# A change to a kernel

A Trainium2 kernel in raw Bass. Each change is traced through the code before it is run; then its result is given, and at the end why.

## The reference

~~~python
import jax, jax.numpy as jnp
from jax import lax
import numpy as np
D_MODEL = 1024
BATCH = 1
SEQ = 1024
DEPTH = 1
DEC_BATCH = 8
DEC_SEQ = 1
PAST_LEN = 4096
PAGE_SIZE = 128
N_HEADS = 8
HEAD_DIM = 64
ATT_DIM = N_HEADS * HEAD_DIM
CONV_DIM = D_MODEL - ATT_DIM
CONV_GROUPS = 8
CONV_WIDTH = 3
Q_BLOCK = 128
EPS = 1e-6
SB_BIAS_INIT = -8.0
PROJ_WIDTHS = (CONV_DIM, CONV_DIM, CONV_DIM, CONV_DIM, ATT_DIM, ATT_DIM, ATT_DIM, ATT_DIM)
PROJ_DIM = 4 * CONV_DIM + 4 * ATT_DIM
kernel_name = "hymba_shortconv_stickbreaking_decode_step"
def _rmsnorm(x, g):
    xf = x.astype(jnp.float32)
    y = xf * lax.rsqrt(jnp.mean(xf * xf, axis=-1, keepdims=True) + EPS)
    return (y * g.astype(jnp.float32)).astype(x.dtype)
def _split_points():
    pts, acc = [], 0
    for w in PROJ_WIDTHS[:-1]:
        acc += w
        pts.append(acc)
    return pts
def _stick_breaking(q, k, v, b_sb, q_pos, k_pos):
    z = jnp.einsum('bqhd,bkhd->bhqk', q, k).astype(jnp.float32) * (HEAD_DIM ** -0.5)
    z = z + b_sb.astype(jnp.float32)[None, :, None, None]
    mask = k_pos[None, :] < q_pos[:, None]
    log_keep = jnp.where(mask, jax.nn.log_sigmoid(-z), 0.0)
    after = lax.cumsum(log_keep, axis=3, reverse=True) - log_keep
    a = jnp.where(mask, jnp.exp(jax.nn.log_sigmoid(z) + after), 0.0)
    return jnp.einsum('bhqk,bkhd->bqhd', a.astype(v.dtype), v)
def _prompt_attend(q, k, v, b_sb):
    B, S, H, Dh = q.shape
    nb = S // Q_BLOCK
    qb = q.reshape(B, nb, Q_BLOCK, H, Dh).transpose(1, 0, 2, 3, 4)
    k_pos = jnp.arange(S, dtype=jnp.int32)
    def block(args):
        q_blk, i = args
        q_pos = i * Q_BLOCK + jnp.arange(Q_BLOCK, dtype=jnp.int32)
        return _stick_breaking(q_blk, k, v, b_sb, q_pos, k_pos)
    o = lax.map(block, (qb, jnp.arange(nb, dtype=jnp.int32)))
    return o.transpose(1, 0, 2, 3, 4).reshape(B, S, H, Dh)
def _sample_attend(q, k, v, b_sb, pool_k, pool_v, page_table):
    Bd, L, H, Dh = q.shape
    past = page_table.shape[1] * pool_k.shape[1]
    past_k = pool_k[page_table].reshape(Bd, past, H, Dh)
    past_v = pool_v[page_table].reshape(Bd, past, H, Dh)
    kk = jnp.concatenate([past_k, k], axis=1)
    vv = jnp.concatenate([past_v, v], axis=1)
    q_pos = past + jnp.arange(L, dtype=jnp.int32)
    k_pos = jnp.arange(past + L, dtype=jnp.int32)
    return _stick_breaking(q, kk, vv, b_sb, q_pos, k_pos)
def _mixer_layer(x, c, conv_prev, attend, w_ada, b_ada, g_pre, w_in, conv_w,
                 g_conv, b_sb, g_attn, w_out, g_post):
    Bsz, L, _ = x.shape
    shift, scale, gate = jnp.split(jax.nn.silu(c) @ w_ada + b_ada, 3, axis=-1)
    h = _rmsnorm(x, g_pre) * (1 + scale[:, None]) + shift[:, None]
    p = h @ w_in
    hc, bc, cc, gc, q, k, v, ga = jnp.split(p, _split_points(), axis=-1)
    u = cc * hc
    u_pad = jnp.concatenate([conv_prev.astype(u.dtype), u], axis=1)
    conv_y = sum(conv_w[i] * u_pad[:, i:i + L] for i in range(CONV_WIDTH))
    new_conv = u_pad[:, L:]
    ya = _rmsnorm(bc * conv_y, g_conv) * jax.nn.silu(gc)
    q = q.reshape(Bsz, L, N_HEADS, HEAD_DIM)
    k = k.reshape(Bsz, L, N_HEADS, HEAD_DIM)
    v = v.reshape(Bsz, L, N_HEADS, HEAD_DIM)
    o = attend(q, k, v, b_sb).reshape(Bsz, L, ATT_DIM)
    yb = _rmsnorm(o, g_attn) * jax.nn.silu(ga)
    m = jnp.concatenate([ya, yb], axis=-1) @ w_out
    y = x + gate[:, None] * _rmsnorm(m, g_post)
    return y, k, v, new_conv
def setup_inputs(seed: int = 0) -> dict:
    key = jax.random.key(seed)
    ks = jax.random.split(key, 20)
    n_pages = PAST_LEN // PAGE_SIZE
    n_used = DEC_BATCH * n_pages
    n_pool = n_used + max(1, n_used // 4)
    f32 = jnp.float32
    D = D_MODEL
    page_table = jax.random.permutation(ks[0], n_pool)[:n_used].reshape(DEC_BATCH, n_pages).astype(jnp.int32)
    return {
        "x_prompt": jax.random.normal(ks[1], (BATCH, SEQ, D), f32),
        "x_sample": jax.random.normal(ks[2], (DEC_BATCH, DEC_SEQ, D), f32),
        "c_prompt": jax.random.normal(ks[3], (BATCH, D), f32),
        "c_sample": jax.random.normal(ks[4], (DEC_BATCH, D), f32),
        "cache_k": jax.random.normal(ks[5], (DEPTH, n_pool, PAGE_SIZE, N_HEADS, HEAD_DIM), f32),
        "cache_v": jax.random.normal(ks[6], (DEPTH, n_pool, PAGE_SIZE, N_HEADS, HEAD_DIM), f32),
        "state_conv": jax.random.normal(ks[7], (DEPTH, DEC_BATCH, CONV_WIDTH - 1, CONV_DIM), f32),
        "page_table": page_table,
        "w_ada": jax.random.normal(ks[8], (DEPTH, D, 3 * D), f32) * (0.5 * D ** -0.5),
        "b_ada": jax.random.normal(ks[9], (DEPTH, 3 * D), f32) * 0.02,
        "g_pre": 1.0 + 0.01 * jax.random.normal(ks[10], (DEPTH, D), f32),
        "w_in": jax.random.normal(ks[11], (DEPTH, D, PROJ_DIM), f32) * D ** -0.5,
        "conv_w": jax.random.normal(ks[12], (DEPTH, CONV_WIDTH, CONV_DIM), f32) * CONV_WIDTH ** -0.5,
        "g_conv": 1.0 + 0.01 * jax.random.normal(ks[13], (DEPTH, CONV_DIM), f32),
        "b_sb": SB_BIAS_INIT + 0.1 * jax.random.normal(ks[17], (DEPTH, N_HEADS), f32),
        "g_attn": 1.0 + 0.01 * jax.random.normal(ks[14], (DEPTH, ATT_DIM), f32),
        "w_out": jax.random.normal(ks[15], (DEPTH, CONV_DIM + ATT_DIM, D), f32) * (CONV_DIM + ATT_DIM) ** -0.5,
        "g_post": 1.0 + 0.01 * jax.random.normal(ks[16], (DEPTH, D), f32),
    }
def reference(x_prompt, x_sample, c_prompt, c_sample, cache_k, cache_v, state_conv,
              page_table, w_ada, b_ada, g_pre, w_in, conv_w, g_conv, b_sb, g_attn, w_out, g_post):
    xp, xs = x_prompt, x_sample
    kp_l, vp_l, cp_l, ks_l, vs_l, cs_l = [], [], [], [], [], []
    for l in range(DEPTH):
        weights = (w_ada[l], b_ada[l], g_pre[l], w_in[l], conv_w[l], g_conv[l],
                   b_sb[l], g_attn[l], w_out[l], g_post[l])
        conv0 = jnp.zeros((xp.shape[0], CONV_WIDTH - 1, CONV_DIM), xp.dtype)
        xp, kp, vp, cp = _mixer_layer(xp, c_prompt, conv0, _prompt_attend, *weights)
        pool_k, pool_v = cache_k[l], cache_v[l]
        attend_s = lambda q, k, v, b, pk=pool_k, pv=pool_v: _sample_attend(q, k, v, b, pk, pv, page_table)
        xs, ksn, vsn, csn = _mixer_layer(xs, c_sample, state_conv[l], attend_s, *weights)
        kp_l.append(kp); vp_l.append(vp); cp_l.append(cp)
        ks_l.append(ksn); vs_l.append(vsn); cs_l.append(csn)
    return (xp, xs, jnp.stack(kp_l), jnp.stack(vp_l), jnp.stack(cp_l),
            jnp.stack(ks_l), jnp.stack(vs_l), jnp.stack(cs_l))
_drawn_inputs = setup_inputs
def setup_inputs(seed=0):
    import zlib
    import numpy as np
    out = dict(_drawn_inputs(seed))
    spreads = {}
    factors = {'g_pre': 4.568, 'g_conv': 8.0, 'b_sb': 7.991, 'g_attn': 8.0, 'g_post': 8.0}
    for name, (base, spread) in spreads.items():
        noise = np.random.default_rng([zlib.crc32(name.encode()), seed]).standard_normal(out[name].shape)
        drawn = base * np.exp(spread * noise) if base else spread * noise
        out[name] = __import__('jax').numpy.asarray(drawn.astype(out[name].dtype))
    for name, factor in factors.items():
        out[name] = (out[name] * factor).astype(out[name].dtype)
    return out
~~~

## The kernel

This version passes the check below. Parts that the changes do not touch are left out, as marked.

~~~python
from contextlib import ExitStack
import concourse.bass as bass
from concourse import mybir
F32 = mybir.dt.float32
BF16 = mybir.dt.bfloat16
I32 = mybir.dt.int32
ALU = mybir.AluOpType
ACT = mybir.ActivationFunctionType
AX_X = mybir.AxisListType.X
P = 128
D = 1024
KT = D // P
SEQ = 1024
TT = SEQ // P
NB = 8
NT = SEQ + NB
NTP = SEQ + 32
CH = NT // 3
HALF = 512
GROUPS = HALF // P
HD = 64
NH = 8
QC = 512
PAGES = 32
NPAIR = PAGES // 2
EPS = 1e-6
CLAMP = 40.0
# ... lines 28 to 31 left out
Q_, K_, V_, GC_, GA_, HC_, CC_, BC_ = range(8)
PART = [4, 5, 6, 3, 7, 0, 2, 1]
PJ = 24
# ... lines 35 to 52 left out
def stick_breaking_mixer(nc, x_prompt, x_sample, c_prompt, c_sample, cache_k, cache_v, state_conv,
# ... lines 54 to 57 left out
    with ctx:
# ... lines 59 to 61 left out
        def sem(name):
            return ctx.enter_context(nc.semaphore(name))
        hT = sb("hT", [P, KT, NTP])
        xy = sb("xy", [P, TT, D])
        ring = sb("ring", [P, 8192])
        wsl = sb("wsl", [P, 4, KT, P])
        qz = sb("qz", [P, 2, SEQ])
        kT = sb("kT", [P, NT])
        vN = sb("vN", [P, TT, P])
        gcb = sb("gcb", [P, NT])
        gab = sb("gab", [P, NT])
        hcb = sb("hcb", [P, NT])
        ub = sb("ub", [P, 2 + NT])
        bcb = sb("bcb", [P, NT])
        tmp = sb("tmp", [P, NT])
        oT = sb("oT", [P, SEQ])
        ssa = sb("ssa", [P, SEQ])
# ... lines 79 to 87 left out
        zb = sb("zb", [P, NH * PAGES])
# ... lines 89 to 99 left out
        e32 = sb("e32", [P, 32])
# ... lines 101 to 107 left out
        gp = sb("gp", [P, D])
        rows = sb("rows", [64, D])
        pages = sb("pages", [1, NB * PAGES], I32)
        stT = sb("stT", [P, GROUPS, NB, 2])
        mods = sb("mods", [P, 2 * KT, 9])
# ... lines 113 to 117 left out
        ada_slot = [ring[:, 4096 * i:4096 * (i + 1)].rearrange("p (k c) -> p k c", k=KT) for i in range(2)]
        yT = xy
        kN = oT[:, :].rearrange("p (t c) -> p t c", t=TT)
        qsel = om
        gps = rows[0:NB, :]
# ... lines 123 to 129 stand in the diff
        v_full = [sem(f"v_full{i}") for i in range(4)]; v_used = sem("v_used")
        pool_const = sem("pool_const"); dve_const = sem("dve_const")
        c_w = sem("c_w"); c_act = sem("c_act"); c_silu = sem("c_silu")
# ... lines 133 to 136 left out
        xT_act = sem("xT_act"); xT_dve = sem("xT_dve"); xT_sdve = sem("xT_sdve")
        ada_ps = sem("ada_ps"); ada_copied = sem("ada_copied")
        mod_ps = sem("mod_ps"); h_ready = sem("h_ready")
        qs_ps = sem("qs_ps"); qs_copied = sem("qs_copied")
        gate_ps = sem("gate_ps"); gate_copied = sem("gate_copied")
        step_dve = sem("step_dve")
        pj_full = sem("pj_full"); pj_free = sem("pj_free")
# ... lines 144 to 148 left out
        a_ready = sem("a_ready"); pv_done = sem("pv_done")
        o_free = sem("o_free")
        prod_ready = sem("prod_ready"); red_done = sem("red_done")
# ... lines 152 to 158 stand in the diff
        kout = sem("kout"); vout = sem("vout"); out_done = sem("out_done")
        wo_full = sem("wo_full"); xr_full = [sem(f"xr_full{i}") for i in range(4)]
        e_w = sem("e_w"); e_exp = sem("e_exp"); e_dve = sem("e_dve"); e_ysT = sem("e_ysT")
# ... lines 162 to 165 left out
        y_out = [sem(f"y_out{i}") for i in range(2)]
        xs = bcb[0:NB, 0:D]
        cnat = gcb[0:9, 0:D]
# ... lines 169 to 176 stand in the diff
            return (gcb if t % 2 else gab)[:, 0:D]
        def mm_(t):
            return (hcb if t % 2 else bcb)[:, 0:D]
        def yo(t):
            return (ub if t % 2 else oT)[:, 0:D]
        def tmp_s(b, k):
# ... lines 183 to 189 stand in the diff
                with eng.Fori(1, GROUPS - 1) as g:
                    body(g, False, False)
                body(GROUPS - 1, False, True)
            else:
                with eng.Fori(1, GROUPS) as g:
                    body(g, False, False)
        block = ctx.enter_context(nc.Block())
        @block.sync
# ... lines 198 to 205 stand in the diff
            sp_e.dma_start(parN[R_GP:R_GP + 8, :],
                           g_pre.rearrange("a (r c) -> (a r) c", c=P)).then_inc(small_in, 16)
            sp_e.dma_start(parN[R_CW:R_CW + 12, :],
                           conv_w.rearrange("a w (r c) -> (a w r) c", c=P)).then_inc(small_in, 16)
            sp_e.dma_start(parN[R_GC:R_GC + 4, :],
                           g_conv.rearrange("a (r c) -> (a r) c", c=P)).then_inc(small_in, 16)
            sp_e.dma_start(parN[R_GA:R_GA + 4, :],
# ... lines 213 to 249 stand in the diff
                                           min_val=0, max_val=cache_k.shape[1] - 1)
                    src = cache[0][bass.ds(page, 1)].rearrange("a p h d -> (a p) (h d)")
                    sp_e.dma_start(dst[:, j, :], src).then_inc(full, 16)
            def load_v(seq, first_q, rr):
                load_pair(vring[:, rr % 4], cache_v, seq, 2 * rr, v_full[rr % 4])
            def body(g, first, last):
                for t in range(SLOTS):
# ... lines 257 to 263 stand in the diff
                            q = 32 * g - 16 * parity + rr
                            if not (first and rr < 4):
                                sp_e.wait_ge(v_used, q - 3)
                            load_v(seq, q, rr)
                    for slot, gg, s in ((3, 0, V_), (4, 0, GC_), (6, 0, GA_), (9, 0, HC_), (11, 0, CC_),
                                        (17, 0, BC_), (23, 1, Q_), (29, 1, K_)):
                        if slot == t and not (first and slot < 6) and not (last and gg):
                            sp_e.wait_ge(pj_full, PJ * (g + gg) + 3 * (s - 3))
                            load_w(g + gg, s)
                    if t == 12:
                        sp_e.wait_ge(pj_free, PJ * g + 8)
                        sp_e.dma_start(v_prompt.rearrange("a b (t p) (g h) d -> g (a b) p t (h d)", p=P, g=GROUPS)[
                            bass.ds(g, 1)].rearrange("a b p t c -> (a b p) t c"), vN[:, :, :]).then_inc(vout, 16)
                    if t == 13:
                        sp_e.wait_ge(ms_free, MS * g + M_KN1 + 1)
                        sp_e.dma_start(k_prompt.rearrange("a b (t p) (g h) d -> g (a b) p t (h d)", p=P, g=GROUPS)[
                            bass.ds(g, 1)].rearrange("a b p t c -> (a b p) t c"), kN[:, :, :]).then_inc(kout, 16)
            run_groups(sp_e, body, last_differs=True)
            for rr in range(NPAIR):
                sp_e.wait_ge(v_used, 32 * GROUPS - 16 + rr - 3)
                load_v(NB - 1, 32 * GROUPS - 16 + rr, rr)
            sp_e.wait_ge(pj_full, PJ * GROUPS)
            sp_e.dma_start(hT[:, :, 0:D], w_out.rearrange("a (k p) n -> p (a k) n", p=P)).then_inc(wo_full, 16)
            sp_e.wait_ge(prod_ready, 32 * GROUPS)
# ... lines 288 to 296 left out
            sp_e.wait_ge(ms_free, MS * GROUPS)
            sp_e.wait_ge(pj_free, PJ * GROUPS)
# ... lines 299 to 312 left out
            sp_e.wait_ge(kout, 16 * GROUPS)
            sp_e.wait_ge(vout, 16 * GROUPS)
# ... lines 315 to 317 left out
        def _(pool):
# ... lines 319 to 335 left out
            def body(g, first, last):
                for t in range(SLOTS):
# ... lines 338 to 340 left out
                    if not (first and t < 2):
                        pool.wait_ge(red_done, 32 * g + t - 1)
                    pool.tensor_tensor(
                        prod[:, t % 2].rearrange("p (j c) -> p j c", j=2), kring[:, t % 4],
                        qb[:, t // 16].unsqueeze(1).to_broadcast([P, 2, HALF]), ALU.mult).then_inc(prod_ready, 1)
# ... lines 346 to 353 left out
                                   half[0:n, 0:1], ALU.pow).then_inc(m_rstd, 1)
        @block.scalar
        def _(act):
# ... lines 357 to 369 stand in the diff
                if t >= 2:
# ... lines 371 to 376 stand in the diff
                run(hT[:, n // 2, 0:HALF], ps[:, n % 4, :], ACT.Copy, xT_act)
            for n in range(4):
                act.wait_ge(ada_ps, n + 1)
# ... lines 380 to 388 stand in the diff
                if m < 3:
                    n = CH if m < 2 else SEQ - 2 * CH
                    cols = slice(CH * m, CH * m + n)
                    nc.scalar.activation(qz[0:HD, 0, cols], src[0:HD, 0:n], ACT.Copy, scale=HD ** -0.5)
                    run(qz[HD:P, 1, cols], src[HD:P, 0:n], ACT.Copy, pj_free, scale=HD ** -0.5)
                elif m < 6:
                    run(kT[:, CH * (m - 3):CH * (m - 2)], src[:, 0:CH], ACT.Copy, pj_free)
                elif m < 8:
                    if m == 6 and not first:
                        act.wait_ge(vout, 16 * g)
                    run(vN[:, 4 * (m - 6):4 * (m - 5), :], src.rearrange("p (t c) -> p t c", t=4), ACT.Copy, pj_free)
                elif m == 8:
                    run(vS[:, bass.ds(g * P, P)], src[0:NB, 0:P], ACT.Copy, pj_free)
                else:
                    s, c = (m - 9) // 3, (m - 9) % 3
                    buf, off = ((gcb, 0), (gab, 0), (hcb, 0), (ub, 2), (bcb, 0))[s]
                    if m == 9 and not first:
# ... lines 406 to 418 stand in the diff
                act.wait_ge(d_exp, 2 * g + k + 1)
                run(zx[:, :], zx[:, :], ACT.Ln, d_ln, bias=1.0)
            def decode_a(g, k, first):
                act.wait_ge(d_t, 2 * g + k + 1)
                if not (first and k == 0):
                    act.wait_ge(v_used, 32 * g - 16 + 16 * k + 16)
                run(apad[:, 0:NH, :], zb[:, :].rearrange("p (h r) -> p h r", h=NH), ACT.Exp, d_a)
            def body(g, first, last):
                act.preload_act_table_set(ACT_SET)
                for t in range(SLOTS + 1):
                    u = t - 8
                    if 0 <= u < NU:
                        lo, z = first_col(u), zc[:, u % 2, first_col(u):QC]
                        act.wait_ge(zc_ready, NU * g + u + 1)
                        run(z, z, ACT.Exp, exp_done)
                        act.wait_ge(exp_done, NU * g + u + 1)
                        run(z, z, ACT.Ln, ln_done, bias=1.0)
                    if 1 <= u <= NU:
# ... lines 437 to 439 left out
                        if not (first and v < 2):
                            act.wait_ge(pv_done, NU * g + v - 1)
                        run(av[:, v % 2, lo:QC], ps[:, Z + v % 3, lo:QC], ACT.Exp, a_ready,
                            bias=bsb[:, bass.ds(2 * g + head, 1)])
                    if t < 8:
                        evac(g, first, t)
                        if t == 7:
# ... lines 447 to 452 stand in the diff
                        decode_ln(g, 0)
                        silu_end(g, 0)
                    if t == 17:
                        decode_a(g, 0, first)
# ... lines 457 to 461 left out
                evac(g, first, 21)
                evac(g, first, 22)
                evac(g, first, 23)
                decode_a(g, 1, first)
                act.wait_ge(ob_ready, g + 1)
                run(tmp[:, 0:SEQ], oT[:, :], ACT.Square, sq_done)
                act.wait_ge(bconv_ready, g + 1)
                run(gab[:, 0:SEQ], hcb[:, 0:SEQ], ACT.Square, sq_done)
# ... lines 470 to 487 left out
        def _(v):
            links = [0]
            def link(ins, base=None):
                links[0] += 1
                ins.then_inc(step_dve, 1)
                v.wait_ge(step_dve, links[0] if base is None else base + links[0])
# ... lines 494 to 496 left out
            v.memset(cT, 0.0).then_inc(dve_const, 1)
            v.memset(hT[:, :, SEQ:NTP], 0.0).then_inc(dve_const, 1)
            v.memset(ub[:, 0:2], 0.0).then_inc(dve_const, 1)
# ... lines 500 to 504 left out
            v.memset(keep[:, :, 0:1], 0.0).then_inc(dve_const, 1)
            v.wait_ge(pool_const, POOL_CONSTS)
# ... lines 507 to 517 stand in the diff
            v.wait_ge(par_full, 1)
            v.tensor_copy(par[:, :], ps[:, DB, 0:NPAR]).then_inc(par_copied, 1)
            v.tensor_copy(stT[:, :, :, :], ps[:, DB, 64:64 + 64].rearrange("p (g b w) -> p g b w", g=GROUPS, b=NB))\
                .then_inc(par_copied, 1)
            v.wait_ge(ssq, TT + 1)
            v.tensor_scalar(ss[:, 0:TT], ss[:, 0:TT], 1.0 / D, EPS, ALU.mult, ALU.add).then_inc(var_ready, 1)
            v.tensor_scalar(ss[0:NB, TT:TT + 1], ss[0:NB, TT:TT + 1], 1.0 / D, EPS, ALU.mult, ALU.add)\
                .then_inc(var_ready, 1)
            v.wait_ge(rstd_ready, 2)
            for t in range(TT):
                v.tensor_scalar(xy[:, t, :], xy[:, t, :], rs[:, t:t + 1], None, ALU.mult).then_inc(x_scaled, 1)
            v.tensor_scalar(xs, xs, rs[0:NB, TT:TT + 1], None, ALU.mult).then_inc(x_scaled, 1)
            for n in range(1, 2 * KT, 2):
                v.wait_ge(xT_full, n + 1)
                v.tensor_copy(hT[:, n // 2, HALF:SEQ], ps[:, n % 4, :]).then_inc(xT_dve, 1)
            v.wait_ge(xT_full, 2 * KT + 1)
            v.tensor_copy(hT[:, :, SEQ:NT], ps[:, MB, 128:128 + NB * KT].rearrange("p (k b) -> p k b", k=KT))\
                .then_inc(xT_sdve, 1)
            v.wait_ge(mod_ps, 1)
            mps = ps[:, MB, 256:256 + 9 * 2 * KT].rearrange("p (k c) -> p k c", c=9)
            link(v.tensor_tensor(mods[:, :, :], mps, par[:, R_BA:R_BA + 16].unsqueeze(2).to_broadcast([P, 16, 9]), ALU.add))
            link(v.tensor_scalar(mods[:, KT:, :], mods[:, KT:, :], 1.0, None, ALU.add))
            link(v.tensor_tensor(mods[:, KT:, :], mods[:, KT:, :],
                                 par[:, R_GP:R_GP + 8].unsqueeze(2).to_broadcast([P, KT, 9]), ALU.mult))
            v.wait_ge(xT_act, KT)
            v.wait_ge(xT_sdve, 1)
            link(v.tensor_tensor(hT[:, :, SEQ:NT], hT[:, :, SEQ:NT], mods[:, KT:, 1:9], ALU.mult))
            v.tensor_tensor(hT[:, :, SEQ:NT], hT[:, :, SEQ:NT], mods[:, 0:KT, 1:9], ALU.add).then_inc(h_ready, 1)
# ... lines 546 to 561 stand in the diff
                v.tensor_scalar(qsel[:, :], qsP[:, :], e32[:, bass.ds(2 * g + k, 1)], None, ALU.mult)\
                    .then_inc(qsel_ready, 1)
            def seq_q_copy(g, k):
                v.wait_ge(ms_full, MS * g + (M_QB1 if k else M_QB0) + 1)
                v.tensor_copy(qb[:, k, :], ps[:, MB, :]).then_inc(ms_free, 1)
            def body(g, first, last):
                links[0] = 0
                base = PRO + g * LINKS
                def lk(ins):
                    link(ins, base)
                def decode_scores(k):
                    lk(v.tensor_tensor(zb[:, :].rearrange("p (h r) -> p h r", h=NH), zd[:, k],
                                       bsb[:, :].unsqueeze(2).to_broadcast([P, NH, PAGES]), ALU.add))
                    v.tensor_scalar(zx[:, :], zb[:, :], CLAMP, None, ALU.min).then_inc(d_zx, 1)
                def decode_softplus(k):
                    v.wait_ge(d_ln, 2 * g + k + 1)
                    v.tensor_tensor(spd[:, :], zb[:, :], zx[:, :], ALU.max).then_inc(d_sp, 1)
                def decode_log_weights(k):
# ... lines 580 to 584 left out
                    ins = v.tensor_tensor(zb[:, :], ps[:, MB, 0:256], zb[:, :], ALU.add)
                    ins.then_inc(ms_free, 1)
                    v.wait_ge(ms_free, MS * g + (M_CUM1 if k else M_CUM0) + 1)
                    v.tensor_tensor(zb[:, :], zb[:, :], tsc[:, :], ALU.add).then_inc(d_t, 1)
                def own_heads(parity):
                    seq = 2 * g - parity
                    v.wait_ge(v_used, NPAIR * (seq + 1))
                    v.tensor_tensor(om[:, :].rearrange("p (h d) -> p h d", h=NH),
                                    ps[:, DB, :].rearrange("p (h d) -> p h d", h=NH),
                                    e32[:, 0:NH].unsqueeze(2).to_broadcast([P, NH, HD]), ALU.mult).then_inc(d_om, 1)
                def own_heads_copy(parity):
                    seq = 2 * g - parity
                    v.wait_ge(d_oT, seq + 1)
                    v.tensor_copy(osT[:, :, bass.ds(seq, 1)], ps[:, DB, 0:GROUPS].unsqueeze(2)).then_inc(d_free, 1)
                seq_q(g, 0)
                seq_q_copy(g, 0)
                for t in range(SLOTS):
# ... lines 602 to 605 left out
                    if u >= 0:
# ... lines 607 to 609 left out
                        v.tensor_scalar(zc[:, u % 2, lo:QC], ps[:, Z + u % 3, lo:QC], bsb[:, bass.ds(2 * g + h, 1)],
                                        CLAMP, ALU.add, ALU.min).then_inc(zc_ready, 1)
                    v.wait_ge(prod_ready, 32 * g + t + 1)
                    r = 2 * (t % 16)
                    v.tensor_reduce(zd[:, t // 16, :, r:r + 2],
                                    prod[:, t % 2].rearrange("p (j h d) -> p h j d", j=2, h=NH), AX_X, ALU.add)\
                        .then_inc(red_done, 1)
                    if u >= 0:
                        v.wait_ge(ln_done, NU * g + u + 1)
                        v.scalar_tensor_tensor(sp[:, u % 2, lo:QC], ps[:, Z + u % 3, lo:QC],
                                               bsb[:, bass.ds(2 * g + h, 1)], zc[:, u % 2, lo:QC],
# ... lines 621 to 626 stand in the diff
                                      ps[:, MB, :].rearrange("p (t c) -> p t c", t=4)).then_inc(ms_free, 1)
                    if t == 10:
                        v.wait_ge(ms_full, MS * g + M_KNS + 1)
                        v.tensor_copy(kS[:, bass.ds(g * P, P)], ps[0:NB, MB, 0:P]).then_inc(ms_free, 1)
                    if t == 11:
# ... lines 632 to 641 stand in the diff
                        decode_softplus(0)
                        if not first:
                            own_heads(1)
                    if t == 17:
                        if not first:
# ... lines 647 to 654 left out
                v.wait_ge(pj_free, PJ * g + 21)
                lk(v.tensor_tensor(ub[:, 2:2 + NT], ub[:, 2:2 + NT], hcb[:, :], ALU.mult))
                decode_softplus(1)
                tap = lambda w: par[:, bass.ds(R_CW + 4 * w + g, 1)]
# ... lines 659 to 670 left out
                v.wait_ge(pj_free, PJ * g + 24)
                v.tensor_copy(samp[:, 1, bass.ds(g, 1), :].rearrange("p a s -> p (a s)"), bcb[:, SEQ:NT])
                v.tensor_tensor(hcb[:, 0:SEQ], hcb[:, 0:SEQ], bcb[:, 0:SEQ], ALU.mult).then_inc(bconv_ready, 1)
                v.wait_ge(bconv_ready, g + 1)
                v.scalar_tensor_tensor(yT[:, bass.ds(g, 1), :].rearrange("p a s -> p (a s)"), hcb[:, 0:SEQ],
                                       par[:, bass.ds(R_GC + g, 1)], gcb[:, 0:SEQ], ALU.mult, ALU.mult)
                v.wait_ge(sq_done, 2 * g + 1)
                v.tensor_tensor(ssb[:, :], ssb[:, :], tmp[:, 0:SEQ], ALU.add)
                v.wait_ge(sq_done, 2 * g + 2)
                v.tensor_tensor(ssa[:, :], ssa[:, :], gab[:, 0:SEQ], ALU.add).then_inc(group_done, 1)
                v.wait_ge(group_done, g + 1)
                assert links[0] == LINKS, links
            def add_later(g, u):
# ... lines 684 to 689 left out
                if fresh:
                    ins = v.tensor_copy(later[:, h, lo:lo + P], sp[:, u % 2, lo:lo + P])
                if lo + fresh < QC:
# ... lines 693 to 707 stand in the diff
                    v.wait_ge(kout, 16 * (g + 1))
                v.tensor_copy(oT[:, QC * c:QC * (c + 1)], ps[:, OB, :]).then_inc(o_free if c == 0 else ob_ready, 1)
                if c == 1:
# ... lines 711 to 713 left out
            v.tensor_tensor(om[:, :].rearrange("p (h d) -> p h d", h=NH), ps[:, DB, :].rearrange("p (h d) -> p h d", h=NH),
                            e32[:, 0:NH].unsqueeze(2).to_broadcast([P, NH, HD]), ALU.mult).then_inc(d_om, 1)
            v.wait_ge(d_oT, NB)
            links[0] = 0
            base = PRO + GROUPS * LINKS
            def lk(ins):
                link(ins, base)
            v.tensor_copy(osT[:, :, NB - 1:NB], ps[:, DB, 0:GROUPS].unsqueeze(2)).then_inc(d_free, 1)
            v.wait_ge(d_free, NB)
            blk = lambda k: tmp[:, 32 * k:32 * k + 32].rearrange("p (g b) -> p g b", g=GROUPS)
            chan = lambda row: par[:, row:row + GROUPS].unsqueeze(2).to_broadcast([P, GROUPS, NB])
# ... lines 725 to 734 left out
            v.tensor_tensor(blk(6), blk(4), samp[:, 2], ALU.mult).then_inc(e_ysT, 1)
            v.tensor_tensor(blk(7), blk(5), samp[:, 3], ALU.mult).then_inc(e_ysT, 1)
            v.wait_ge(conv_ps, 1)
            lk(v.tensor_copy(om[0:NB, :], ps[0:NB, MB, :]))
            v.tensor_copy(qb[0:2, 0, :], ps[0:2, DB, :]).then_inc(conv_sb, 1)
            v.wait_ge(ss_ps, 1)
            lk(v.tensor_scalar(ss[:, 0:16], ps[:, OB, 0:16], 1.0 / HALF, EPS, ALU.mult, ALU.add))
            v.tensor_scalar(ss[0:NB, 16:18], ps[0:NB, OB, 16:18], 1.0 / HALF, EPS, ALU.mult, ALU.add).then_inc(ss_var, 1)
            v.wait_ge(ss_rstd, 2)
            for t in range(TT + 1):
# ... lines 745 to 754 left out
                v.tensor_scalar(ss[0:n, 20 + t % 2:21 + t % 2], ss[0:n, 24 + t % 2:25 + t % 2], 1.0 / D, EPS,
                                ALU.mult, ALU.add).then_inc(m_var, 1)
# ... lines 757 to 763 left out
                ins = v.tensor_tensor(yo(t)[0:n], yo(t)[0:n], kring[0:n, t % 4].rearrange("p j c -> p (j c)"), ALU.add)
                ins.then_inc(y_ready, 1)
        @block.tensor
        def _(pe):
            def mm(out, l, r, start, stop):
                return nc.tensor.matmul(out, l, r, start=start, stop=stop, skip_group_check=True)
# ... lines 770 to 774 left out
            pe.wait_ge(small_in, 16 * N_SMALL)
# ... lines 776 to 781 left out
            def strips(bank, lhs, slot, n):
                pe.wait_ge(ada_full[n % 2], 16 * (n // 2 + 1))
                for k in range(KT):
                    j = k % 4
                    last = mm(ps[32 * j:32 * j + 32, bank, :], lhs(k), ada_slot[n % 2][:, k, :], k < 4, k >= 4)
                return last
            def ada(n, chunk):
                if n >= 2:
                    pe.wait_ge(ada_copied, n - 1)
                strips(PJB + n % 2, lambda k: cT[:, k, :], n % 2, chunk).then_inc(ada_ps, 1)
# ... lines 792 to 794 left out
            for n in range(2 * KT):
                if n >= 4:
                    pe.wait_ge(xT_dve if n % 2 else xT_act, (n - 4) // 2 + 1)
                for j in range(4):
                    last = nc.tensor.transpose(ps[:, n % 4, P * j:P * (j + 1)],
                                               xy[:, 4 * (n % 2) + j, P * (n // 2):P * (n // 2 + 1)], ident[:, :])
                last.then_inc(xT_full, 1)
            for k in range(KT):
                last = nc.tensor.transpose(ps[:, MB, P + NB * k:P + NB * (k + 1)], xs[:, P * k:P * (k + 1)],
                                           ident[0:NB, 0:NB])
            last.then_inc(xT_full, 1)
            ada(2, 2)
            ada(3, 3)
            pe.wait_ge(ada_copied, 4)
            pe.wait_ge(xT_sdve, 1)
            for k in range(2 * KT):
                last = mm(ps[:, MB, 256 + 9 * k:265 + 9 * k], ada_cols(P * k, P), e32[:, 0:9], True, True)
            last.then_inc(mod_ps, 1)
# ... lines 813 to 832 stand in the diff
                        if chunk == 0:
                            pe.wait_ge(w_full[part % 4], 16 * (2 * g + part // 4 + 1))
                        if not (first and m < 2):
                            pe.wait_ge(pj_free, PJ * g + m - 1)
                    for k in ks:
                        last = mm(ps[:, PJB + m % 2, 0:CH], wsl[:, part % 4, k, :], hT[:, k, CH * chunk:CH * (chunk + 1)],
                                  k == 0, k == KT - 1)
                    if ks[-1] == KT - 1:
                        last.then_inc(pj_full, 1)
                def values(m):
                    pe.wait_ge(pj_free, PJ * g + m - 1)
                    if m == 6:
                        pe.wait_ge(w_full[V_], 16 * (2 * g + 1))
                    if m < 8:
                        for j in range(4):
                            for k in range(KT):
# ... lines 849 to 858 left out
                def spread_q(k):
                    misc_ready(M_QB1 if k else M_QB0)
                    pe.wait_ge(qsel_ready, 2 * g + k + 1)
                    mm(ps[:, MB, :], ones[:, :], qsel[:, :], True, True).then_inc(ms_full, 1)
                def cumulate(k):
# ... lines 864 to 866 left out
                    mm(ps[:, MB, 256:512], nones[:, :], spd[:, :], True, True).then_inc(ms_full, 1)
# ... lines 868 to 876 left out
                def scores(u):
                    c, i, h = UNITS[u]
                    lo = first_col(u)
                    if u == 0:
                        pe.wait_ge(pj_free, PJ * g + 6)
# ... lines 882 to 888 left out
                def suffix(u):
# ... lines 890 to 896 left out
                    mm(ps[:, Z + u % 3, lo:QC], ntri[:, :], sp[:, u % 2, lo:QC], False, True).then_inc(c_full, 1)
                def outputs(u):
# ... lines 899 to 901 left out
                    if u == 0:
                        pe.wait_ge(pj_free, PJ * g + 8)
# ... lines 904 to 909 left out
                def key_rows(n):
                    misc_ready(M_KN0 + n)
                    if n < 2:
                        for j in range(4):
                            last = nc.tensor.transpose(ps[:, MB, P * j:P * (j + 1)],
                                                       kT[:, P * (4 * n + j):P * (4 * n + j + 1)], ident[:, :])
                    else:
                        last = nc.tensor.transpose(ps[0:NB, MB, 0:P], kT[:, SEQ:NT], ident[:, :])
                    last.then_inc(ms_full, 1)
                for t in range(8):
                    if t < 3:
                        project(t, Q_, t)
                    elif t < 6:
                        project(t, K_, t - 3)
                    else:
# ... lines 925 to 930 stand in the diff
                    u = t - 8
                    if u < NU:
                        scores(u)
                        m = 9 + u // 2
                        ks = range(0, 4) if u % 2 == 0 else range(4, 8)
                        part, chunk = GC_ + (m - 9) // 3, (m - 9) % 3
                        project(m, part, chunk, ks[0:2])
# ... lines 938 to 943 left out
                    if u < NU:
                        project(m, part, chunk, ks[2:4])
                    if u >= 2:
# ... lines 947 to 952 stand in the diff
                        own_heads_T(1)
                    page_values(t)
# ... lines 955 to 957 left out
            def value_pair(seq, q, rr, done_before):
# ... lines 959 to 963 left out
                for j in range(2):
                    r = 2 * rr + j
                    strip = 32 * (r % 4)
                    last = mm(ps[strip:strip + 32, DB, :], apad[:, :, r], vring[:, rr % 4, j, :], r < 4, r >= PAGES - 4)
# ... lines 968 to 979 left out
            pe.wait_ge(group_done, GROUPS)
            pe.wait_ge(ms_free, MS * GROUPS)
# ... lines 982 to 987 left out
            pe.wait_ge(ob_ready, GROUPS)
# ... lines 989 to 1036 left out
~~~

## The check

Each version is built for the chip and then run in the instruction-level simulator with its race detector on. The run must end, and the outputs must be finite and agree with the reference within bounds. A version can fail by a data race, a semaphore race, a deadlock, NaN or inf, wrong values, a read of memory that it has not written, or a refusal by the build. The simulator fills memory that was never written with NaN and refuses most reads of bytes that still belong to an earlier tile.

## Change 1, to the kernel above

~~~diff
--- before.py
+++ after.py
@@ -123,7 +123,7 @@
         kS, vS = rows[32:32 + NB, 0:HALF], rows[32:32 + NB, HALF:D]
         ps = ctx.enter_context(nc.psum_tensor("ps", [P, 8, HALF], F32))
         Z, OB, PJB, DB, MB = 0, 3, 4, 6, 7
-        small_in = sem("small_in"); x_in = [sem(f"x_in{i}") for i in range(2)]
+        small_in = sem("small_in"); c_in = sem("c_in"); gate_in = sem("gate_in"); gate_step = sem("gate_step"); silu_done = sem("silu_done"); ssa_zero = sem("ssa_zero"); x_in = [sem(f"x_in{i}") for i in range(2)]
         ada_full = [sem(f"ada_full{i}") for i in range(2)];
         w_full = [sem(f"w_full{i}") for i in range(4)]
         k_full = [sem(f"k_full{i}") for i in range(4)]
@@ -152,7 +152,7 @@
         d_zx = sem("d_zx"); d_exp = sem("d_exp"); d_ln = sem("d_ln"); d_sp = sem("d_sp")
         d_t = sem("d_t"); d_a = sem("d_a")
         d_om = sem("d_om"); d_oT = sem("d_oT"); d_free = sem("d_free")
-        sw_ready = sem("sw_ready"); s_exp = sem("s_exp"); s_ln = sem("s_ln"); s_max = sem("s_max")
+        s_abs = sem("s_abs"); s_exp = sem("s_exp"); s_ln = sem("s_ln"); s_min = sem("s_min")
         s_sig = sem("s_sig")
         ob_ready = sem("ob_ready"); bconv_ready = sem("bconv_ready"); sq_done = sem("sq_done")
         group_done = sem("group_done")
@@ -169,8 +169,8 @@
         cwk = gab[0:9, 0:D]
         parN = qb[0:NPAR, 0, 0:P]
         stN = qb[0:2 * NB, 1, :].rearrange("p (r c) -> p r c", c=P)
-        cT = vN[:, 0:2, :].rearrange("p a (k c) -> p (a k) c", k=4)
-        bb = oT[:, :]
+        cT = zb[:, :].rearrange("p (k c) -> p k c", k=KT)
+        bb = ub[:, 2:2 + D]
         adaA = prod[:, :, :].rearrange("p a b -> p (a b)")
         adaB = ssa[:, :]
         def ma(t):
@@ -183,7 +183,7 @@
             return tmp[:, 192 + 32 * b + 8 * k:200 + 32 * b + 8 * k]
         def ada_cols(lo, n):
             return adaA[:, lo:lo + n] if lo < 2048 else adaB[:, lo - 2048:lo - 2048 + n]
-        N_SMALL = 13
+        N_SMALL = 9
         def run_groups(eng, body, last_differs=False):
             body(0, True, False)
             if last_differs:
@@ -198,8 +198,21 @@
         def _(sp_e):
             def bcast(ap, n):
                 return ap.to_broadcast([P, n])
-            sp_e.dma_start(cnat[0:1, :], c_prompt).then_inc(small_in, 16)
-            sp_e.dma_start(cnat[1:9, :], c_sample).then_inc(small_in, 16)
+            ada_v = w_ada.rearrange("a (k p) (n c) -> n p (a k) c", p=P, c=HALF)
+            w_v = w_in.rearrange("a (k p) (s g c) -> s g p (a k) c", p=P, s=8, g=GROUPS)
+            x_v = x_prompt.rearrange("b (h t p) d -> h p (b t) d", p=P, h=2)
+            def load_w(g, s):
+                src = w_v[PART[s]][bass.ds(g, 1)].rearrange("a p k c -> (a p) k c")
+                sp_e.dma_start(wsl[:, s % 4, :, :], src).then_inc(w_full[s % 4], 16)
+            ADA_FREE = {2: 1, 3: 2, 4: 3, 5: 4, 7: 5}
+            def load_ada(n, src):
+                if n >= 2:
+                    sp_e.wait_ge(ada_ps, ADA_FREE[n])
+                sp_e.dma_start(ada_slot[n % 2], src).then_inc(ada_full[n % 2], 16)
+            sp_e.dma_start(cnat[0:1, :], c_prompt).then_inc(c_in, 16)
+            sp_e.dma_start(cnat[1:9, :], c_sample).then_inc(c_in, 16)
+            sp_e.dma_start(xy[:, 0:4, :], x_v[0]).then_inc(x_in[0], 16)
+            load_ada(0, ada_v[0])
             sp_e.dma_start(xs, x_sample.rearrange("b l d -> (b l) d")).then_inc(small_in, 16)
             sp_e.dma_start(parN[R_BA:R_BA + 16, :],
                            b_ada[:, 0:2048].rearrange("a (r c) -> (a r) c", c=P)).then_inc(small_in, 16)
@@ -213,37 +226,22 @@
                            g_attn.rearrange("a (r c) -> (a r) c", c=P)).then_inc(small_in, 16)
             sp_e.dma_start(stN, state_conv.rearrange("a b w (r c) -> (a b w) r c", c=P)).then_inc(small_in, 16)
             sp_e.dma_start(bsb[:, :], bcast(b_sb, NH)).then_inc(small_in, 16)
-            sp_e.dma_start(gp[:, :], bcast(g_post, D)).then_inc(small_in, 16)
-            sp_e.dma_start(bb, bcast(b_ada[:, 2048:3072], D)).then_inc(small_in, 16)
             sp_e.dma_start(pages[:, :], page_table.rearrange("(a b) n -> a (b n)", a=1)).then_inc(small_in, 16)
             sp_e.dma_start(conv_sample[0, :, 0, :], state_conv[0, :, 1, :]).then_inc(out_done, 16)
-            ada_v = w_ada.rearrange("a (k p) (n c) -> n p (a k) c", p=P, c=HALF)
-            w_v = w_in.rearrange("a (k p) (s g c) -> s g p (a k) c", p=P, s=8, g=GROUPS)
-            x_v = x_prompt.rearrange("b (h t p) d -> h p (b t) d", p=P, h=2)
-            def load_w(g, s):
-                src = w_v[PART[s]][bass.ds(g, 1)].rearrange("a p k c -> (a p) k c")
-                sp_e.dma_start(wsl[:, s % 4, :, :], src).then_inc(w_full[s % 4], 16)
-            def load_ada(n, src):
-                if 2 <= n < 6:
-                    sp_e.wait_ge(ada_ps, n - 1)
-                elif n == 6:
-                    sp_e.wait_ge(qs_ps, 1)
-                sp_e.dma_start(ada_slot[n % 2], src).then_inc(ada_full[n % 2], 16)
-            sp_e.dma_start(xy[:, 0:4, :], x_v[0]).then_inc(x_in[0], 16)
-            load_ada(0, ada_v[0])
             sp_e.dma_start(xy[:, 4:8, :], x_v[1]).then_inc(x_in[1], 16)
             load_ada(1, ada_v[1])
+            load_ada(2, ada_v[2])
+            load_ada(3, ada_v[3])
+            load_ada(4, w_in[0, :, 2048:2560].rearrange("(k p) c -> p k c", p=P))
             load_w(0, 0)
             load_w(0, 1)
-            load_ada(2, ada_v[2])
-            load_ada(3, ada_v[3])
+            sp_e.dma_start(gp[:, :], bcast(g_post, D)).then_inc(gate_in, 16)
+            sp_e.dma_start(bb, bcast(b_ada[:, 2048:3072], D)).then_inc(gate_in, 16)
             load_w(0, 2)
             load_w(0, 3)
-            load_ada(4, w_in[0, :, 2048:2560].rearrange("(k p) c -> p k c", p=P))
             load_ada(5, ada_v[4])
-            load_ada(6, ada_v[5])
             sp_e.wait_ge(small_in, 16 * N_SMALL)
-            sp_e.wait_ge(ada_ps, 6)
+            sp_e.wait_ge(qs_ps, 1)
             def load_pair(dst, cache, seq, r, full):
                 for j in range(2):
                     page = sp_e.value_load(pages[0:1, bass.ds(seq * PAGES + (PAGES - 1 - r - j), 1)],
@@ -257,7 +255,11 @@
                     if not (first and t < 4):
                         sp_e.wait_ge(prod_ready, 32 * g + t - 3)
                     load_pair(kring[:, t % 4], cache_k, 2 * g + t // 16, 2 * (t % 16), k_full[t % 4])
+                    if first and t == 5:
+                        load_ada(7, ada_v[5])
                     parity, prs = pairs_of(t)
+                    if first and t == 18:
+                        sp_e.wait_ge(ada_ps, 6)
                     if not (first and parity == 1):
                         for rr in prs:
                             seq = 2 * g - parity
@@ -357,13 +359,14 @@
             def run(out, in_, func, done, **kw):
                 nc.scalar.activation(out, in_, func, **kw).then_inc(done, 1)
             act.preload_act_table_set(ACT_SET)
-            act.wait_ge(small_in, 16 * N_SMALL)
+            act.wait_ge(c_in, 32)
+            run(cwk, cnat, ACT.Abs, c_act)
+            act.wait_ge(c_act, 1)
+            run(cwk, cwk, ACT.Exp, c_act, scale=-1.0)
+            act.wait_ge(c_act, 2)
+            run(cwk, cwk, ACT.Ln, c_act, bias=1.0)
             act.wait_ge(c_w, 1)
             run(cwk, cwk, ACT.Exp, c_act)
-            act.wait_ge(c_act, 1)
-            run(cwk, cwk, ACT.Ln, c_act, bias=1.0)
-            act.wait_ge(c_w, 2)
-            run(cwk, cwk, ACT.Exp, c_act, scale=-1.0)
             for t in range(TT):
                 if t % 4 == 0:
                     act.wait_ge(x_in[t // 4], 16)
@@ -371,6 +374,7 @@
                     act.wait_ge(ssq, t - 1)
                 run((tmp if t % 2 else hcb)[:, 0:D], xy[:, t, :], ACT.Square, ssq, accum_out=ss[:, t:t + 1])
             act.wait_ge(ssq, TT)
+            act.wait_ge(small_in, 16 * N_SMALL)
             run(tmp[0:NB, 0:D], xs, ACT.Square, ssq, accum_out=ss[0:NB, TT:TT + 1])
             for n in range(0, 2 * KT, 2):
                 act.wait_ge(xT_full, n + 1)
@@ -380,9 +384,9 @@
                 run(ada_cols(HALF * n, HALF), ps[:, PJB + n % 2, :], ACT.Copy, ada_copied)
             act.wait_ge(qs_ps, 1)
             run(qsP[:, :], ps[:, DB, :], ACT.Copy, qs_copied, scale=HD ** -0.5)
-            for n in range(4, 6):
-                act.wait_ge(ada_ps, n + 1)
-                run(ada_cols(HALF * n, HALF), ps[:, PJB + n % 2, :], ACT.Copy, ada_copied)
+            def gate_strips(n):
+                act.wait_ge(ada_ps, 5 + n)
+                run(ada_cols(HALF * (4 + n), HALF), ps[:, DB, :], ACT.Copy, ada_copied)
             def evac(g, first, m):
                 act.wait_ge(pj_full, PJ * g + m + 1)
                 src = ps[:, PJB + m % 2, :]
@@ -406,13 +410,17 @@
                         act.wait_ge(group_done, g)
                     run(buf[:, off + CH * c:off + CH * (c + 1)], src[:, 0:CH], ACT.Copy, pj_free)
             def silu_mid(g, k):
-                act.wait_ge(sw_ready, 2 * g + k + 1)
-                run(tmp[:, :], tmp[:, :], ACT.Exp, s_exp)
+                act.wait_ge(pj_free, PJ * g + (15 if k else 12))
+                if k:
+                    act.wait_ge(silu_done, 2 * g + 1)
+                run(tmp[:, :], (gab if k else gcb)[:, :], ACT.Abs, s_abs)
+                act.wait_ge(s_abs, 2 * g + k + 1)
+                run(tmp[:, :], tmp[:, :], ACT.Exp, s_exp, scale=-1.0)
                 act.wait_ge(s_exp, 2 * g + k + 1)
                 run(tmp[:, :], tmp[:, :], ACT.Ln, s_ln, bias=1.0)
             def silu_end(g, k):
-                act.wait_ge(s_max, 2 * g + k + 1)
-                run(tmp[:, :], tmp[:, :], ACT.Exp, s_sig, scale=-1.0)
+                act.wait_ge(s_min, 2 * g + k + 1)
+                run(tmp[:, :], tmp[:, :], ACT.Exp, s_sig)
             def decode_ln(g, k):
                 act.wait_ge(d_zx, 2 * g + k + 1)
                 run(zx[:, :], zx[:, :], ACT.Exp, d_exp)
@@ -447,6 +455,8 @@
                             evac(g, first, 8)
                     elif t < SLOTS and u % 2 == 1:
                         evac(g, first, 9 + u // 2)
+                    if first and t in (4, 10):
+                        gate_strips(t // 10)
                     if t == 15:
                         silu_mid(g, 0)
                     if t == 16:
@@ -507,11 +517,9 @@
             v.tensor_reduce(e32[:, :], ident[:, :].rearrange("p (a i) -> p i a", a=4), AX_X, ALU.add)\
                 .then_inc(dve_const, 1)
             v.wait_ge(dve_const, 12)
-            v.wait_ge(small_in, 16 * N_SMALL)
-            v.tensor_scalar(cwk, cnat, -1.0, CLAMP, ALU.mult, ALU.min).then_inc(c_w, 1)
-            v.wait_ge(c_act, 2)
-            v.scalar_tensor_tensor(cwk, cnat, -1.0, cwk, ALU.mult, ALU.max).then_inc(c_w, 1)
             v.wait_ge(c_act, 3)
+            v.scalar_tensor_tensor(cwk, cnat, 0.0, cwk, ALU.min, ALU.subtract).then_inc(c_w, 1)
+            v.wait_ge(c_act, 4)
             v.tensor_tensor(cwk, cnat, cwk, ALU.mult).then_inc(c_silu, 1)
             v.wait_ge(cT_full, 1)
             v.tensor_copy(cT[:, :, 0:9], ps[:, MB, 0:9 * KT].rearrange("p (k c) -> p k c", k=KT)).then_inc(cT_copied, 1)
@@ -546,16 +554,24 @@
             for k in range(KT):
                 v.tensor_scalar(hT[:, k, 0:SEQ], hT[:, k, 0:SEQ], mods[:, KT + k, 0:1], mods[:, k, 0:1],
                                 ALU.mult, ALU.add).then_inc(h_ready, 1)
-            for n in range(2):
+            PRO = links[0]
+            def gates(n):
                 cols = slice(HALF * n, HALF * (n + 1))
-                v.wait_ge(gate_ps, n + 1)
-                link(v.tensor_tensor(gps[:, cols], ps[0:NB, MB, :], bb[0:NB, cols], ALU.add))
-                link(v.tensor_tensor(gps[:, cols], gps[:, cols], gp[0:NB, cols], ALU.mult))
-                link(v.tensor_tensor(bb[:, cols], ps[:, Z, :], bb[:, cols], ALU.add))
-                v.tensor_tensor(gp[:, cols], gp[:, cols], bb[:, cols], ALU.mult).then_inc(gate_copied, 1)
-            v.wait_ge(gate_copied, 2)
-            link(v.memset(ssa[:, :], 0.0))
-            PRO = links[0]
+                gs = 3 * n
+                if n == 0:
+                    v.wait_ge(gate_in, 32)
+                v.wait_ge(gate_ps, 2 * n + 1)
+                v.tensor_tensor(gps[:, cols], ps[0:NB, DB, :], bb[0:NB, cols], ALU.add).then_inc(gate_step, 1)
+                v.wait_ge(gate_step, gs + 1)
+                v.tensor_tensor(gps[:, cols], gps[:, cols], gp[0:NB, cols], ALU.mult).then_inc(gate_step, 1)
+                v.wait_ge(gate_step, gs + 2)
+                v.wait_ge(gate_ps, 2 * n + 2)
+                v.tensor_tensor(bb[:, cols], ps[:, DB, :], bb[:, cols], ALU.add).then_inc(gate_step, 1)
+                v.wait_ge(gate_step, gs + 3)
+                v.tensor_tensor(gp[:, cols], gp[:, cols], bb[:, cols], ALU.mult)
+                if n == 1:
+                    v.memset(ssa[:, :], 0.0).then_inc(ssa_zero, 1)
+                    v.wait_ge(ssa_zero, 1)
             def seq_q(g, k):
                 if k == 0 and isinstance(g, int):
                     v.wait_ge(qs_copied, 1)
@@ -621,6 +637,8 @@
                                                ALU.add, ALU.max).then_inc(sp_ready, 1)
                     if u >= 1:
                         add_later(g, u - 1)
+                    if first and t in (6, 12):
+                        gates(t // 12)
                     if t in (8, 9):
                         v.wait_ge(ms_full, MS * g + M_KN0 + t - 8 + 1)
                         v.tensor_copy(kN[:, 4 * (t - 8):4 * (t - 7), :],
@@ -632,10 +650,8 @@
                         seq_q(g, 1)
                     if t == 13:
                         seq_q_copy(g, 1)
-                    if t in (14, 20):
-                        silu_start(g, gcb if t == 14 else gab, 11 if t == 14 else 14)
                     if t in (15, 21):
-                        silu_max(g, gcb if t == 15 else gab, t == 21)
+                        silu_min(g, gcb if t == 15 else gab, t == 21)
                     if t in (16, 22):
                         silu_mul(g, gcb if t == 16 else gab, t == 22)
                     if t == 16:
@@ -693,15 +709,12 @@
                     ins = v.tensor_tensor(later[:, h, lo + fresh:QC], later[:, h, lo + fresh:QC],
                                           sp[:, u % 2, lo + fresh:QC], ALU.add)
                 ins.then_inc(later_ready, 1)
-            def silu_start(g, x, use):
-                v.wait_ge(pj_free, PJ * g + use + 1)
-                v.tensor_scalar(tmp[:, :], x[:, :], -1.0, CLAMP, ALU.mult, ALU.min).then_inc(sw_ready, 1)
-            def silu_max(g, x, k):
+            def silu_min(g, x, k):
                 v.wait_ge(s_ln, 2 * g + int(k) + 1)
-                v.scalar_tensor_tensor(tmp[:, :], x[:, :], -1.0, tmp[:, :], ALU.mult, ALU.max).then_inc(s_max, 1)
+                v.scalar_tensor_tensor(tmp[:, :], x[:, :], 0.0, tmp[:, :], ALU.min, ALU.subtract).then_inc(s_min, 1)
             def silu_mul(g, x, k):
                 v.wait_ge(s_sig, 2 * g + int(k) + 1)
-                v.tensor_tensor(x[:, :], x[:, :], tmp[:, :], ALU.mult)
+                v.tensor_tensor(x[:, :], x[:, :], tmp[:, :], ALU.mult).then_inc(silu_done, 1)
             def out_copy(g, c):
                 v.wait_ge(pv_done, NU * g + (8 if c == 0 else NU))
                 if c == 0:
@@ -813,20 +826,19 @@
             pe.wait_ge(h_ready, 1)
             pe.wait_ge(par_copied, 2)
             strips(DB, lambda k: hT[:, k, SEQ:NTP], 0, 4).then_inc(qs_ps, 1)
-            for n, chunk in ((4, 5), (5, 6)):
-                ada(n, chunk)
-            for n in range(2):
+            pe.wait_ge(h_ready, KT + 1)
+            pe.wait_ge(qs_copied, 1)
+            pe.wait_ge(ada_copied, 4)
+            def gate_strips(n):
+                if n:
+                    pe.wait_ge(gate_step, 3)
+                strips(DB, lambda k: cT[:, k, :], 1, 5 + 2 * n).then_inc(ada_ps, 1)
+            def gate_sums(n):
                 pe.wait_ge(ada_copied, 5 + n)
-                pe.wait_ge(xT_act, KT)
-                if n:
-                    pe.wait_ge(gate_copied, n)
-                mm(ps[0:NB, MB, :], e32[:, 1:9], ada_cols(2048 + HALF * n, HALF), True, True)
-                mm(ps[:, Z, :], e32[:, 0:1].to_broadcast([P, P]), ada_cols(2048 + HALF * n, HALF), True, True)\
+                mm(ps[0:NB, DB, :], e32[:, 1:9], ada_cols(2048 + HALF * n, HALF), True, True).then_inc(gate_ps, 1)
+                pe.wait_ge(gate_step, 3 * n + 1)
+                mm(ps[:, DB, :], e32[:, 0:1].to_broadcast([P, P]), ada_cols(2048 + HALF * n, HALF), True, True)\
                     .then_inc(gate_ps, 1)
-            pe.wait_ge(gate_copied, 2)
-            pe.wait_ge(h_ready, KT + 1)
-            pe.wait_ge(ada_copied, 6)
-            pe.wait_ge(qs_copied, 1)
             def body(g, first, last_):
                 def project(m, part, chunk, ks=range(KT)):
                     if ks[0] == 0:
@@ -925,6 +937,10 @@
                         values(t)
                     if t == 2:
                         spread_q(0)
+                    if first and t == 4:
+                        gate_strips(0)
+                    if first and t == 6:
+                        gate_sums(0)
                     page_values(t)
                 values(8)
                 for t in range(8, SLOTS + 2):
@@ -947,6 +963,10 @@
                         outputs(u - 2)
                     if t in (8, 9, 10):
                         key_rows(t - 8)
+                    if first and t == 9:
+                        gate_strips(1)
+                    if first and t == 12:
+                        gate_sums(1)
                     if t == 12:
                         spread_q(1)
                     if t == 16 and not first:
~~~

### Trace

1. Hunks in order.
- Semaphores: adds c_in, gate_in, gate_step, silu_done, ssa_zero, s_abs, s_min; drops sw_ready, s_max.
- cT moves from vN to zb (256 columns, 8x32). bb moves from oT to ub[:, 2:1026]. N_SMALL goes from 13 to 9.
- SP: cnat counts on c_in; gp and bb on gate_in. Ada loads run 0,1,2,3,4,5, with 7 at t==5 of group 0. The wait before pages becomes qs_ps 1, and an ada_ps 6 wait stands at t==18.
- ACT: silu(c) now goes by Abs/Exp/Ln/Exp. The gate strips copy from DB at t 4 and 10. silu_mid starts with Abs.
- DVE: new c sequence, small_in wait removed, gates(n) at t 6 and 12, PRO taken earlier, silu_start gone, silu_min.
- PE: gate_strips at t 4 and 9, gate_sums at t 6 and 12, all in bank DB. The gate_copied waits go.

2. Counts. The small_in DMAs left are xs, BA, GP, CW, GC, GA, stN, bsb and pages: 9, matching N_SMALL. c_in reaches 32 and gate_in 32, both waited in full. By the Trainium skill's DMA page only the full increment means landed data, and these waits are full.

3. Does DVE lose ordering with the small loads? Its first `cnat` read follows `v.wait_ge(c_act, 3)`, and ACT waited c_in 32. Its par reads come through PE, which waits small_in. xs and bsb follow ssq TT+1, which ACT reaches after its own small_in wait. Ordered.

4. c numerics. cwk = ln(1+exp(-|c|)); DVE forms min(c,0)-cwk = log sigmoid; the fourth ACT op exponentiates, and DVE waits c_act 4. ACT waits 1 and 2 between its own steps, and c_w 1 before the last. Abs is in every table set by the Trainium skill's ScalarE page, so `ACT_SET` (its definition left out) should cover it.

5. Ada slots. ADA_FREE: n=2 waits ada_ps 1, 3 waits 2, 4 waits 3, 5 waits 4 (slot 1, last read by ada(3)), 7 waits 5 (gate_strips(0)). PE waits in strips: n=4 needs ada_full[0] at 48 (loads 0,2,4); n=5 needs ada_full[1] at 48 (1,3,5); n=7 needs 64 (1,3,5,7). Load 7 is issued only after PE consumed 48, so two loads never share the semaphore at an undecided wait.

6. Ring overlap. Do the page loads land on live ada weights? The kring and vring definitions are left out; the shapes make 4096 columns each. Slot 0 is last read by the qs strips, and SP waits qs_ps 1 before any K page. Slot 1 is last read by gate_strips(1), giving ada_ps 6, and SP waits that at t==18. pairs_of is left out. Were a V load to come at t 17, `prod_ready` 14 implies red_done 12, thus DVE's reduce at t 11, which follows unit 3's scores and so PE's t 9 strips. This holds with K in the first half, the reading the waits imply; the printed lines do not show it.

7. Bank DB. gate_strips(0) follows qs_copied 1. ACT copies at ada_ps 5 and gives ada_copied 5; gate_sums(0) waits 5, writes rows 0:8, gate_ps 1. DVE reads, gate_step 1; PE waits 1, writes the full bank, gate_ps 2; DVE reads, gate_step 3. gate_strips(1) waits 3. Second round: ada_ps 6, ada_copied 6, gate_ps 3, gate_step 4, gate_ps 4, gate_step 6. The next DB writer is value_pair: spread_q(1) on PE waits qsel_ready 2, which DVE issues after gates(1). No access is left unordered.

8. Removed PE waits. Bank MB's last prologue reader is DVE's mods op, before h_ready, and PE waits KT+1. Banks 0-3 were read by ACT (xT_act KT, waited by DVE before h_ready) and DVE itself. Banks 4 and 5 are covered by ada_copied 4.

9. Deadlock, first group. SP at t 5 waits ada_ps 5, from PE at t 4, needing w slots 0 and 1, load 5 and ACT's evacuations: all already issued. ACT at t 4 waits the same strips. PE at t 6 waits gate_step 1 from DVE at t 6, which needs prod_ready 7, hence K pair 6, issued by SP after load 7. Pool needs nothing of PE there. GA's load at slot 6 waits pj_full 3. The knot unties. At t 12: PE has issued scores(4) before gate_sums(1); DVE's zc, ln_done 5 and sp come before gates(1); K pair 12 precedes SP's other waits; CC's at slot 11 wants pj_full 9, met after values(8). `t // 10` and `t // 12` both give 0 then 1. It progresses.

10. Buffers. zb/cT: PE's last cT read precedes gate_ps 3; the first decode write to zb needs all of zd[:, 0], so t >= 15, after gates(1). ub/bb: ACT's first ub copy is m=18, at u=19, t=27; its zc_ready waits put it after gates(1). ssa: ACT writes cols 0:512 and 512:1024 as adaB; the memset follows gate_ps 4, and the accumulation is at group end after ssa_zero. gp is multiplied without an increment, yet the next DVE instruction, the memset, increments and is waited for on the in-order queue (n=0 is followed by many such). The second gps step waits before gp is overwritten.

11. PRO. Seven link calls leave the prologue, and PRO is read after the remaining ones; gates uses gate_step, so LINKS per body is unchanged.

12. silu in tmp. Could ACT's Abs overwrite tmp that DVE still reads? k=1 waits silu_done 2g+1. k=0 in later groups follows the m==9 wait on group_done g, given after the ssb add. pj_free 12 covers m 9..11 and 15 covers 12..14, copied at t 13 and 19. s_abs, s_exp, s_ln reach 2g+k+1 each. silu_min forms min(x,0)-ln(1+exp(-|x|)), exponentiated with no sign, so the sigmoid. The second silu_mid call is in lines left out; it must sit near t 21, as before.

13. Leftover names: gate_copied no longer increments; a hidden wait on it would hang, but none is printed after the change.

14. Weighing. No fault is found. The riskiest new access is the ada_slot[1] reuse during group 0 alongside the page rings, closed by `sp_e.wait_ge(ada_ps, 6)`, with qs_ps 1 for the other half. DB's reuse is closed by the gate_step chain. The forecast is a pass, with doubt only over left-out lines.

Verdict before the run: it passes the check (chance of passing: 83 in 100).

### Result

The version passed the check.

## Why change 1 passed

A near version gave wrong values:

~~~text
output 0 (1, 1024, 1024): relative error 5.602e+00 (under 2e-2 is asked for); farthest at (0, 114, 573): 201.97930908203125 for -2.1283698081970215
output 1 (8, 1, 1024): relative error 5.320e+00 (under 2e-2 is asked for); farthest at (4, 0, 519): -104.59339141845703 for 0.22553282976150513
output 2 (1, 1, 1024, 8, 64): relative error 8.407e-07 (under 2e-2 is asked for); farthest at (0, 0, 942, 5, 40): -14.072624206542969 for -14.072657585144043
output 3 (1, 1, 1024, 8, 64): relative error 8.420e-07 (under 2e-2 is asked for); farthest at (0, 0, 189, 4, 13): -16.617013931274414 for -16.616981506347656
[cut]
~~~

From that version to this one:

~~~diff
--- before.py
+++ after.py
@@ -170,5 +170,5 @@
         parN = qb[0:NPAR, 0, 0:P]
         stN = qb[0:2 * NB, 1, :].rearrange("p (r c) -> p r c", c=P)
-        cT = vN[:, 0:2, :].rearrange("p a (k c) -> p (a k) c", k=4)
+        cT = zb[:, :].rearrange("p (k c) -> p k c", k=KT)
         bb = ub[:, 2:2 + D]
         adaA = prod[:, :, :].rearrange("p a b -> p (a b)")
~~~

The change moves the last two gate strips from the prologue into group 0, so `cT` must live longer. PE reads it in `gate_strips(0)` at t 4 and `gate_strips(1)` at t 9. In between, ACT's `evac` of m 6 and 7 fills `vN`. `cT = zb[:, :].rearrange("p (k c) -> p k c", k=KT)` keeps it clear. The first decode write to `zb` needs `zd[:, 0]` complete. DVE issues it after `gates(1)`, whose `v.wait_ge(gate_ps, 2 * n + 1)` follows the last strip. PE completes matmuls in order by the Trainium skill's TensorE page.

The near version differs only in placing `cT` in `vN[:, 0:2, :]`. `values(7)` and the `pj_free` wait of `project(9, ...)`, which asks for 8, put the whole V write before the t 9 strips. The overwrite is thus ordered: no race, just V values in place of silu(c), hence finite wrong gates. Only the gate half for columns 512 to 1023 is spoiled. The worst points named, columns 573 and 519, lie there, while outputs 2 and 3 agree to about 8e-7. The rule is buffer lifetime, from the code.

On a chip. No chip run of this version is shown, and a pass in the simulator leaves that open.

The trace in hindsight. The forecast was right. Step 10 decided it: it places the last `cT` read before `gate_ps` 3 and the first `zb` write after `gates(1)`. The trace did not ask what the old place in `vN` would have done, and step 14 named `ada_slot[1]` as the riskiest access instead. Step 7 is false in "waits qsel_ready 2, which DVE issues after gates(1)": `seq_q(g, 1)` stands under `if t == 11:`, before `gates(1)` at t 12. The bank is likely kept by the decode chain: `apad` needs `d_t`, which DVE gives after `gates(1)`; the wait in `value_pair` is left out. Steps 6, 12 and 13 leaned on left-out lines (ring views and `pairs_of`, the second `silu_mid`, old `gate_copied` waits); the pass settles them for the simulator only.

To carry over. When work is moved from a prologue into a pipelined body, list each operand buffer it still reads and find the first body write to those bytes. Semaphores can order an overwrite perfectly and still leave wrong data.
